# A change to a kernel

A Trainium2 kernel in raw Bass. Each change is traced through the code before it is run; then its result is given, and at the end why.

## The inputs

From the reference program:

~~~python
D_MODEL = 1024
BATCH = 1
SEQ = 256
DEPTH = 2
BLOCK = 128
NORM_EPS = 1e-6
SWA_WINDOW = 128
SWA_HEADS = 4
SWA_KV_HEADS = 2
SWA_HEAD_DIM = 64
CONV_WIDTH = 256
CONV_K = 3
MLA_HEADS = 4
MLA_Q_RANK = 256
MLA_KV_RANK = 128
MLA_NOPE_DIM = 64
MLA_ROPE_DIM = 32
MLA_V_DIM = 64
ROPE_THETA = 10000.0
SB_HEADS = 4
SB_HEAD_DIM = 64
GROUP_WIDTH = 256
N_GROUPS = 4
D_MIX = GROUP_WIDTH * N_GROUPS
A_Q = SWA_HEADS * SWA_HEAD_DIM
A_KV = SWA_KV_HEADS * SWA_HEAD_DIM
SB_W = SB_HEADS * SB_HEAD_DIM
IN_SIZES = (A_Q, A_KV, A_KV,
            CONV_WIDTH, CONV_WIDTH, CONV_WIDTH,
            MLA_Q_RANK, MLA_KV_RANK, MLA_ROPE_DIM,
            SB_W, SB_W, SB_W,
            D_MIX)
D_IN = int(sum(IN_SIZES))
SPLIT_IDX = [int(v) for v in np.cumsum(IN_SIZES)[:-1]]
N_META = 16
DN_HEADS = 4
DN_DK = 128
DN_DV = 128
DN_KEY = DN_HEADS * DN_DK
DN_VAL = DN_HEADS * DN_DV
CONV_W = 4
CHUNK = 64
SA_HEADS = 8
SA_DH = 64
SA_W = SA_HEADS * SA_DH
IDX_HEADS = 8
IDX_DH = 64
K_MAX = 256
def setup_inputs(seed=0):
    out = dict(first_inputs(seed))
    for name, value in second_inputs(seed + 1).items():
        if name != "x":
            out[name + "_2"] = value
    return out
def setup_inputs(seed=0):
    import zlib
    import numpy as np
    out = dict(_drawn_inputs(seed))
    spreads = {}
    factors = {'attn_sinks': 2.828,
     'conv_b': 4.582,
     'mla_q_norm': 2.947,
     'dn_norm_g_2': 8.0,
     'b_grp_2': 8.0,
     'b_rtr_2': 7.144}
    for name, (base, spread) in spreads.items():
        noise = np.random.default_rng([zlib.crc32(name.encode()), seed]).standard_normal(out[name].shape)
        drawn = base * np.exp(spread * noise) if base else spread * noise
        out[name] = __import__('jax').numpy.asarray(drawn.astype(out[name].dtype))
    for name, factor in factors.items():
        out[name] = (out[name] * factor).astype(out[name].dtype)
    return out
~~~

## The kernel

This version passes the check below. Parts that the changes do not touch are left out, as marked.

~~~python
from contextlib import ExitStack
import numpy as np
import concourse.bass as bass
# ... lines 4 to 9 stand in the diff
P = 128
D = 1024
KC = D // P
SEQ = 256
META = 16
T = SEQ + META
LAYERS = 2
COL = [0, META, META + P]
# ... lines 18 to 21 left out
ONCE = (9, 10)
LASTING = (11, 12)
ALL_SLOTS = 13
SLOT = 2048
CEN_AT, ONCE_AT, APART = 6464, 10336, 3136
MQ, MKV, MKR, SV, DV, SQ, SK, DQ, DK, CB, CC, CX, GATE = 0, 2, 3, 4, 5, 7, 9, 10, 12, 14, 16, 18, 20
# ... lines 28 to 41 left out
EXPERTS = 32
GROUPS = 4
D_EXP = 256
PAIRS = EXPERTS // 2
PER_GROUP = EXPERTS // GROUPS
PAIRS_A_GROUP = PER_GROUP // 2
GROUP_SLOTS = P
EXPERT_SLOTS = GROUP_SLOTS // 2
CROWD = GROUP_SLOTS
NO_ROW = 4096
SENT = GROUPS - 1
ITEMS_MIX2 = ITEMS_P2 + ITEMS_WO
PAIR_ITEMS = 6
ITEMS_MOE = PAIR_ITEMS * PAIRS
# ... lines 56 to 60 left out
    after = {3: [("latent_sums",)], 5: [("latent_q",)], 6: [("latent_k",)], 7: [("latent_v",), ("latent_rot",)],
             8: [("tokens",)], 9: [("scores", 0)], 10: [("scores", 1)], 11: [("turn", 0)], 12: [("weigh", 0), ("scores", 2)],
             13: [("turn", 1)], 14: [("weigh", 1), ("scores", 3)], 15: [("turn", 2), ("square", 0)], 16: [("weigh", 2), ("norm", 0)],
             17: [("turn", 3)], 18: [("weigh", 3), ("square", 1)], 19: [("norm", 1), ("stick_z",)],
             20: [("stick_soft",), ("conv", 0)], 21: [("conv", 1)], 22: [("stick_sums",)], 23: [("square", 2)],
             24: [("stick_probs",)], 25: [("stick_out",), ("norm", 2), ("square", 3)], 26: [("norm", 3)]}
# ... lines 67 to 152 left out
def diagonal(t):
    w = min(ROWS[t], HALF)
    return [slice(b, b + w) for b in range(0, ROWS[t], w)]
# ... lines 156 to 165 left out
    at = 0
# ... lines 167 to 174 left out
NP1 = _columns(P1, [("w_uq", 2 * 384), ("w_ukv", 512), ("g_post", D)])
NP2 = _columns(P2, [("br", 36), ("wr", KC * 36), ("ln1_g", D), ("ln1_b", D), ("ln2_g", D), ("ln2_b", D)])
NLEV = 6
HALF = P // 2
# ... lines 179 to 185 stand in the diff
    def put(name, a, rows=slice(None)):
        lo, hi = CONSTS[name]
        c[rows, lo:hi] = np.asarray(a, np.float32).reshape(-1, hi - lo)
    p, f = np.arange(P)[:, None], np.arange(P)[None, :]
    put("ident", p == f)
    put("ones", np.ones((P, P)))
    put("tri", p >= f)
    put("upper", np.where(f >= p, 0.0, NEG))
    put("strict", f > p)
    causal = np.where(f <= p, 0.0, NEG)
    put("swa_mask", np.concatenate([np.where(f > p, 0.0, NEG), causal], 1))
    put("mla_mask", np.concatenate([0.0 * causal, causal], 1))
    pc, fc = np.arange(P)[:, None] % HALF, np.arange(HALF)[None, :]
    put("ident_c", pc == fc)
    put("lev_u", (pc // 2 == fc // 2) & (pc % 2 < 1) & (fc % 2 >= 1))
# ... lines 201 to 204 left out
    put("lev_l", np.concatenate(lev, 1))
    rot = np.zeros((P, P))
# ... lines 207 to 210 left out
    put("rot", rot)
    r96 = np.zeros((P, 32))
# ... lines 213 to 215 left out
    put("rot96", r96)
    half = np.float32(10000.0) ** (-np.arange(16, dtype=np.float32) / np.float32(16))
    put("freq", np.tile(half, 8)[:, None])
    inv = np.float32(1.0) / (np.float32(10000.0) ** (np.arange(0, 64, 2, dtype=np.float32) / np.float32(64)))
    ang = (np.arange(T, dtype=np.float32)[:, None] * inv[None, :]).astype(np.float32)
    put("cos", np.tile(np.cos(ang).T, (4, 1)))
    put("sin", np.tile(np.sin(ang).T, (4, 1)))
    sel = np.zeros((P, 4 * P))
    selb = np.zeros((P, 4 * P))
    for h in range(4):
        sel[h, h * P:(h + 1) * P] = 1.0
        selb[32 + h, h * P:(h + 1) * P] = 1.0
    put("sel", sel)
    put("selb", selb)
    key = np.arange(T)[None, :]
# ... lines 231 to 240 stand in the diff
    return c
class Linked:
    def __init__(self, eng, own):
        self.eng, self.own, self.n = eng, own, {}
# ... lines 245 to 249 left out
def moe_order():
    order = [("up", 0, h, e) for h in range(2) for e in range(2)]
    for i in range(1, PAIRS + 1):
        if i < PAIRS:
# ... lines 254 to 256 left out
class Ring:
    def __init__(self):
        self.slot, self.landed, self.after = {}, {}, {}
        self.count, self.last = {}, {}
        mixers = 0
        for blk, n in ((1, ITEMS1), (2, ITEMS_MIX2)):
            for l in range(LAYERS):
# ... lines 264 to 266 left out
                if blk == 2:
                    own = [self.slot[2, l, i] for i in range(ITEMS_P2 - 2, ITEMS_MIX2)]
                    rest = [*range(SLOTS, SLOTS + MORE_SLOTS), *own[2:], *LASTING]
                    places = own[0:2] + list(ONCE) + rest
                    cycle = own[0:2] + list(ONCE[:1]) + rest
                    while len(places) < len(moe_order()):
                        places += cycle
                    for j, (kind, i, h, e) in enumerate(moe_order()):
                        if kind == "up":
                            freed = ("up_used", 2 * PAIRS * l + 2 * i + h + 1)
                        else:
                            freed = ("down_used", PAIRS * l + i + 1)
# ... lines 279 to 283 left out
        self.after[item] = self.last.get(slot)
        self.last[slot] = freed
def program(nc, A, out):
    with ExitStack() as ctx:
        def sb(name, *shape):
            return ctx.enter_context(nc.sbuf_tensor(name, [P, *shape], F32))
        layer_sems = []
        def sem(name):
            return ctx.enter_context(nc.semaphore(name))
# ... lines 293 to 295 left out
        ring = sb("ring", SLOTS, SLOT)
        projT = sb("projT", N2, T)
        res = sb("res", 3, D)
        hT = sb("hT", KC, T)
        prm = sb("prm", max(NP1, NP2))
        few = sb("few_now", NF)
        cst = sb("cst", NC_)
        cosT = sb("cosT", SEQ)[:, :]
# ... lines 304 to 311 stand in the diff
        comb_dram = nc.dram_tensor("comb_dram", (EXPERTS, T), F32, kind="Internal").ap()
        items = Ring()
        def more(at, *shape):
            n = int(np.prod(shape))
            v = arena[:, at:at + n]
            if len(shape) == 2:
                v = v.rearrange("p (a b) -> p a b", b=shape[1])
            if len(shape) == 3:
# ... lines 320 to 325 stand in the diff
        ident, ones, tri = const("ident"), const("ones"), const("tri")
        few_all = const("few")
        slot_in = [sem(f"slot_in{i}") for i in range(ALL_SLOTS)]
        ring_used = sem("ring_used")
# ... lines 330 to 347 left out
        rows_fetched = sem("rows_fetched")
# ... lines 349 to 377 left out
        names_2 = [
                 "gates_in", "gates_log_ready", "decay_sums_ready", "gate_rows_done", "gate_rows_copied",
# ... lines 380 to 385 left out
                 "state_step_done", "state_ready", "z_sigmoid_ready", "delta_squares",
                 "delta_rms_ready", "delta_gated", "rope_ready", "index_done",
                 "index_relu_ready", "index_summed"]
        names_3 = [
# ... lines 390 to 396 stand in the diff
                 "group_sums_copied", "experts_back", "group_tokens_ready",
                 ]
        in_place_of = {"all_turned": "pair_gathered", "all_cleared": "pair_sigmoid_ready", "all_stored": "pair_tokens_copied",
# ... lines 400 to 406 stand in the diff
        def s(n):
            return S[n]
        def place_of(slot):
            if slot < SLOTS:
                return ring[:, slot, :]
            if slot in ONCE:
                return arena[:, ONCE_AT + SLOT * (slot - ONCE[0]):ONCE_AT + SLOT * (slot - ONCE[0] + 1)]
            if slot == LASTING[0]:
                return prm[:, NP2 - 4 * D:NP2 - 2 * D]
            at = (NQ if slot == SLOTS + 2 else AQ) * T + (slot - SLOTS) % 2 * SLOT
            return projT.rearrange("p c t -> p (c t)")[:, at:at + SLOT]
# ... lines 418 to 430 left out
        block = ctx.enter_context(nc.Block())
# ... lines 432 to 465 left out
        def _(sp):
            freed_by = {"ring_used": ring_used, "up_used": up_used, "down_used": down_used}
            def load(item, src):
# ... lines 469 to 472 left out
                sp.dma_start(halves_of(slot), src if len(src.shape) == 3 else src.rearrange("p (f n) -> p f n", f=2))\
# ... lines 474 to 542 left out
        def blocks3(i, small_i, second=0):
            own = slice(256 * second, 256 * second + 256)
# ... lines 545 to 552 left out
        assert a3 <= 20 * T
# ... lines 554 to 564 left out
        upw, ad = more(ad, 2, SLOT)
        downw, ad = more(ad, SLOT)
        rtmp, _ = more(ONCE_AT + len(ONCE) * SLOT, T)
# ... lines 568 to 570 left out
        masks = [const("mla_mask")[:, P:2 * P], projT[:, NV + 2, :], projT[:, NV + 3, :]]
# ... lines 572 to 580 left out
        rstd = small[:, 0:4]
        ssum = small[:, 4:8]
        mx = small[:, 8:16]
        rsum = small[:, 16:24]
        sinkn = small[:, 24:32]
        eps6 = small[:, 32:33]
        eps5 = small[:, 33:34]
        nega = small[:, 34:35]
        lnm = small[:, 36:40]
        kdf = small[:, 120:132]
        neg_e = small[:, 48:60]
        max8 = small[:, 60:68]
        ssq = small[:, 68:72]
        wi = small[:, 72:96]
        elast = small[:, 96:108]
        ecol = small[:, 108:120]
# ... lines 597 to 612 stand in the diff
        chosen_rows = [late_rows[:, 0], hT.rearrange("p k n -> p (k n)")[:, 0:D], late_rows[:, 1]]
        flag = ctx.enter_context(nc.sbuf_tensor("flag", [P, 1], I32))
        def branch(eng):
            eng.wait_ge(s("crowded_ready"), 1)
# ... lines 617 to 621 left out
        def bc(ap, n, axis):
            shape = list(ap.shape)
            shape.insert(axis, n)
            return ap.unsqueeze(axis).broadcast_to(shape)
# ... lines 626 to 631 left out
        def job_qk(job, h):
            t = job[1]
            first, nk, _ = job_keys(job)
            qc = slice(COL[t], COL[t] + ROWS[t])
            kcols = slice(first, first + nk)
            r = slice(64 * (h % 2), 64 * (h % 2) + 64)
            if job[0] == "swa":
                r = slice(64 * (h // 2), 64 * (h // 2) + 64)
# ... lines 640 to 656 left out
        def job_scores(job):
            rows, nk = ROWS[job[1]], job_keys(job)[1]
            return halves(0, nk)[0:rows]
# ... lines 660 to 686 left out
        def pe_turn(pe, jobs, j):
            job = jobs[j]
            rows = ROWS[job[1]]
            first, _, tiles = job_keys(job)
# ... lines 691 to 694 left out
            for kt in tiles:
                c0 = COL[kt] - first
                for h in range(4):
                    tr = pe.transpose(ps[0:ROWS[kt], turned_bank(job, kt), h * rows:(h + 1) * rows],
                                      sbuf[0:rows, j % 2, score_place(job, h), c0:c0 + ROWS[kt]], ident[0:rows, 0:rows])
            tr.then_inc(s("probs_turned"), 1)
        def pe_weigh(pe, jobs, j):
            job = jobs[j]
            rows = ROWS[job[1]]
# ... lines 704 to 715 left out
        def vec_mask(v, V, jobs, j):
            job = jobs[j]
            rows = ROWS[job[1]]
            _, nk, _ = job_keys(job)
# ... lines 720 to 732 left out
        def act_exp(a, L, jobs, j):
            job = jobs[j]
            rows = ROWS[job[1]]
            _, nk, _ = job_keys(job)
# ... lines 737 to 745 left out
        def vec_norm(v, V, jobs, j):
            job = jobs[j]
            rows = ROWS[job[1]]
            _, nk, _ = job_keys(job)
# ... lines 750 to 756 left out
        def act_turned(a, L, jobs, j):
            job = jobs[j]
            rows = ROWS[job[1]]
# ... lines 760 to 764 left out
        def act_out(a, L, jobs, j):
            job = jobs[j]
            rows = ROWS[job[1]]
# ... lines 768 to 784 left out
        def _(pe):
# ... lines 786 to 799 left out
            def head_turn(b, t, src):
                n = ROWS[t]
                banks = head_banks(b, t)
                for half in range(len(banks)):
# ... lines 804 to 813 left out
                    for k in range(KC // len(banks)):
                        c = 4 * half + k
                        tr = pe.transpose(ps[:, banks[half], n * k:n * k + n], src[0:n, c * P:(c + 1) * P], ident[0:n, 0:n])
                    tr.then_inc(head_turned, 1)
# ... lines 818 to 847 left out
            for k in range(KC):
                if k >= 4:
                    pe.wait_ge(head_act if k % 2 else head_vec, k // 2 - 1)
                for t in range(2):
                    tr = pe.transpose(ps[:, k % 4, t * P:(t + 1) * P], xn[:, t, k * P:(k + 1) * P], ident)
                tr.then_inc(head_turned, 1)
            for l in range(LAYERS):
# ... lines 855 to 861 left out
                for step in mixer_order_1():
# ... lines 863 to 898 left out
                    elif kind == "tokens":
                        pe.wait_ge(s("latent_v_copied"), 1)
                        pe.wait_ge(s("projection_copied"), DV + 2)
                        for t in range(2):
                            cs = slice(COL[t + 1], COL[t + 1] + P)
                            pe.transpose(ps[:, 4, t * P:(t + 1) * P], projT[:, SV, cs], ident)
                            for c in range(2):
                                tr = pe.transpose(ps[:, 0, (2 * t + c) * P:(2 * t + c + 1) * P], projT[:, DV + c, cs],
                                                  ident)
                        tr.then_inc(s("values_turned"), 1)
# ... lines 909 to 953 left out
            for l in range(LAYERS):
# ... lines 955 to 960 left out
                def router_turn(p, t):
                    n = ROWS[t]
                    for half in range(2):
# ... lines 964 to 970 left out
                        tr.then_inc(s("router_in_turned"), 1)
# ... lines 972 to 1010 left out
                for step in steps(l):
# ... lines 1012 to 1028 left out
                    elif kind == "gate_columns":
# ... lines 1030 to 1032 left out
                        tr.then_inc(s("gate_cols_done"), 1)
# ... lines 1034 to 1043 left out
                    elif kind == "tokens":
# ... lines 1045 to 1048 left out
                        tr.then_inc(s("seven_written"), 1)
# ... lines 1050 to 1091 left out
                    elif kind == "a_turn":
# ... lines 1093 to 1099 left out
                        if c < META_JOB:
                            for t in (1, 2):
                                for kt, (k0, kn) in enumerate(KEY_TILES[0:t + 1]):
                                    for h in range(2):
                                        b, at = (2 + t, (2 * kt + h) * P) if kt < 2 else (2, h * P)
                                        tr = pe.transpose(ps[0:kn, b, at:at + P], s2[:, t - 1, h, k0:k0 + kn], ident)
                        else:
                            for i in range(2 * HEAD_PAIRS):
                                tr = pe.transpose(ps[0:META, 3, META * i:META * (i + 1)], s0[0:META, i, :],
                                                  ident[0:META, 0:META])
                        tr.then_inc(s("probs_turned"), 1)
# ... lines 1111 to 1143 left out
                    if kind == "keys":
# ... lines 1145 to 1147 left out
                        for h in range(4):
                            tr = pe.transpose(ps[0:n, bx, h * P:(h + 1) * P], cv[:, h, cs], ident)
                        tr.then_inc(s("delta_keys_turned"), 1)
# ... lines 1151 to 1162 left out
                    elif kind == "values_in":
                        pe.wait_ge(s("conv_silu_ready"), 12)
                        for h in range(4):
                            tr = pe.transpose(ps[0:n, 7, h * P:(h + 1) * P], cv[:, 8 + h, cs], ident)
                        tr.then_inc(s("seven_written"), 1)
                    elif kind == "lower":
# ... lines 1169 to 1171 left out
                        for h in range(4):
                            for r in diagonal(t):
                                tr = pe.matmul(ps[r, by, h * w:(h + 1) * w], uT[t][r, h, r], ident[r, r], start=True, stop=True)
                        if t:
                            low, high = diagonal(t)
                            pe.wait_ge(s("delta_keys_copied"), upper_made["keys", t])
                            for h in range(4):
                                tr = pe.matmul(ps[high, bx, h * w:(h + 1) * w], uT[t][low, h, high], ident[low, low],
                                               start=True, stop=True)
                        tr.then_inc(s("lower_done"), 1)
                    elif kind == "level_p":
# ... lines 1183 to 1191 left out
                        for h in range(4):
                            if t and i == levels(t) - 1:
                                low, high = diagonal(t)
# ... lines 1195 to 1264 left out
                def turn_group(g):
                    if g:
                        pe.wait_ge(s("group_selected"), g + 1)
                        pe.wait_ge(s("pair_rows_copied"), 2 * (PAIRS_A_GROUP * g - 3))
                    if g == GROUPS - 1:
                        for t in tiles:
                            n = ROWS[t]
                            tr = pe.transpose(ps[:, 4, COL[t]:COL[t] + n], xsel[0:n, t, :], ident[0:n, 0:n])
                        tr.then_inc(s("group_turned"), 1)
# ... lines 1274 to 1281 left out
                    mm.then_inc(s("group_places_in"), 1)
# ... lines 1283 to 1286 left out
                for t in tiles:
                    for u in range(t0, t + 1):
                        m = ROWS[u]
                        mm = pe.matmul(ps[:, 7, 32 * t:32 * t + 32], const("strict" if u == t else "ones")[0:m, :],
# ... lines 1291 to 1299 left out
                def expert_all(i, e):
# ... lines 1301 to 1312 left out
                    for d in range(KC):
                        if d >= 4:
                            pe.wait_ge(s("all_summed"), n * KC + (d - 3 + KC))
# ... lines 1316 to 1319 left out
                    pe.wait_ge(s("all_summed"), n * KC + 2 * KC)
                def experts_all():
                    drain()
                    pe.wait_ge(s("all_lined"), 1)
                    for t in tiles:
                        tr = pe.transpose(ps[0:EXPERTS, 7, COL[t]:COL[t] + ROWS[t]], lg[0:ROWS[t], t, 320:352],
                                          ident[0:ROWS[t], 0:ROWS[t]])
                    tr.then_inc(s("all_turned"), 1)
                    pe.wait_ge(s("all_copied"), 1)
                    with pe.Fori(0, PAIRS) as i:
                        for e in range(2):
                            expert_all(i, e)
                    for t in norm_order(l):
                        for d in range(KC):
# ... lines 1334 to 1337 left out
                            tr = pe.matmul(o, yacc[:, d, COL[t]:COL[t] + ROWS[t]], ident, start=True, stop=True)
                            if d == KC - 1 or d == 3 and t == 2:
                                tr.then_inc(s("experts_back"), 1)
                def up_half(i, h):
                    w = [expert_in(pe, ("up", l, i, h, e)) for e in range(2)]
                    pe.wait_ge(s("pair_tokens_copied"), copies_of(i) - (h == 0))
                    if h == 0 and i:
                        pe.wait_ge(s("pair_hidden_ready"), i)
# ... lines 1346 to 1351 left out
                def turn(i):
                    pe.wait_ge(s("pair_hidden_ready"), i + 1)
                    for f in range(2):
                        tr = pe.transpose(ps[:, 1, P * f:P * (f + 1)], xh[:, P * f:P * (f + 1)], ident)
                    tr.then_inc(s("pair_hidden_turned"), 1)
                def down(i):
                    w = [expert_in(pe, ("down", l, i, 0, e)) for e in range(2)]
                    pe.wait_ge(s("pair_hidden_copied"), i + 1)
# ... lines 1360 to 1385 stand in the diff
                                       psel[:, 2 * q:2 * q + 2, :], start=True, stop=True)
                        if k % 4 == 3:
                            mm.then_inc(s("pair_gathered"), 1)
# ... lines 1389 to 1407 stand in the diff
                    if q == 0:
                        pe.wait_ge(s("pairs_turned_copied"), g + 1)
                        if g:
# ... lines 1411 to 1418 stand in the diff
                    gather_pair(0)
# ... lines 1420 to 1425 stand in the diff
                            add_up(i - 2)
                        if q == 1:
                            turn_pairs(g)
                        if q == 2 and g + 1 < GROUPS:
                            turn_group(g + 1)
                        up_half(i, 1)
                        if i % 2 and i + 1 < PAIRS:
# ... lines 1433 to 1437 left out
                        elif i % 2 and i + 1 < PAIRS:
                            gather_two(i + 1, 1)
                    def back(t):
                        for half in range(2):
                            pe.wait_ge(s("group_sums_copied"), 2 * (GROUPS - 1) + half + 1)
                            mm = pe.matmul(ps[0:ROWS[t], 2 * t + half, :], xselT[:, COL[t]:COL[t] + ROWS[t]],
# ... lines 1444 to 1446 left out
                    turn(PAIRS - 1)
                    add_up(PAIRS - 2)
                    down(PAIRS - 1)
                    add_up(PAIRS - 1)
                    back(1)
                    if t0 == 0:
                        for q in range(4):
                            mm = pe.matmul(ps[32 * q:32 * q + META, 0, 0:256], xselT[:, 0:META],
# ... lines 1455 to 1470 left out
        def _(a):
# ... lines 1472 to 1601 left out
            for l in range(LAYERS):
# ... lines 1603 to 1610 left out
                for step in steps(l):
# ... lines 1612 to 1620 left out
                    elif kind == "gates":
                        a.wait_ge(s("gates_in"), 1)
# ... lines 1623 to 1661 left out
                    elif kind == "lower":
# ... lines 1663 to 1668 left out
                        if t:
                            high = diagonal(t)[1]
# ... lines 1671 to 1712 left out
                    elif kind == "index":
                        _, t, q = step
# ... lines 1715 to 1762 left out
                for norm in range(2):
# ... lines 1764 to 1807 left out
                    def expert_all(i, e):
                        n = i * 2 + e
                        a.wait_ge(s("all_summed"), n * KC + KC)
# ... lines 1811 to 1820 left out
                    def experts_all():
                        a.wait_ge(s("all_copied"), 1)
                        a.wait_ge(rows_fetched, 16 * (GROUPS * l + 1))
# ... lines 1824 to 1829 left out
                    def tokens_in(i):
                        for half in range(2):
                            a.wait_ge(s("pair_gathered"), copies_of(i) - 1 + half)
# ... lines 1833 to 1840 left out
                    def turned_in():
                        a.wait_ge(s("group_turned"), 1)
                        a.activation(xselT[:, COL[t0]:T], ps[:, 4, COL[t0]:T], ACT.Copy)\
                            .then_inc(s("group_turned_copied"), 1)
                    def gate_sigmoid(i):
                        a.wait_ge(up_used, 2 * PAIRS * l + 2 * i + 2)
                        if i:
                            a.wait_ge(s("pair_hidden_ready"), i)
# ... lines 1849 to 1883 left out
        def _(v):
# ... lines 1885 to 2031 left out
            for l in range(LAYERS):
# ... lines 2033 to 2043 left out
                for step in steps(l):
# ... lines 2045 to 2051 left out
                        V(v.tensor_copy(gsm[64:72, :], projT[64:72, SM, :]), s("gates_in"))
# ... lines 2053 to 2110 left out
                    elif kind == "index":
                        _, t, q = step
                        nk = COL[t] + ROWS[t]
                        v.wait_ge(s("index_relu_ready"), 4 * (t - 1) + q + 1)
                        for h in range(2):
                            w = wi[:, 8 * t + 2 * q + h:8 * t + 2 * q + h + 1]
                            x = rl[:, 2 * (q % 2) + h, 0:nk]
                            if q == 0 and h == 0:
                                caus = const("caus" if t == 1 else "caus2")[:, 0:nk]
# ... lines 2120 to 2220 left out
                    elif kind == "level_q":
# ... lines 2222 to 2226 left out
                        if t and last:
                            low, high = diagonal(t)
# ... lines 2229 to 2295 left out
                desc = bc(const("desc"), nt, 1)
# ... lines 2297 to 2305 left out
                def select(g):
                    for t in tiles:
                        n = ROWS[t]
                        ins = v.tensor_scalar(xsel[0:n, t, :], const("slots")[0:n], lg[0:n, t, 384 + g:385 + g], None,
                                              ALU.is_equal)
                    ins.then_inc(s("group_selected"), 1)
                    v.wait_ge(s("group_selected"), g + 1)
# ... lines 2313 to 2320 left out
                for k in range(2):
# ... lines 2322 to 2325 left out
                    V(v.tensor_tensor(c(320, 32), c(320, 32), desc, ALU.mult))
# ... lines 2327 to 2335 left out
                V(v.tensor_tensor(c(99, 1), c(98, 1), c(96, 1), ALU.subtract), s("choices_ready"))
                V(v.tensor_reduce(mx[:, 1:2], lg[:, 2, 388:392], AX, ALU.max))
                codes = const("row_codes").rearrange("p (t r) -> p t r", r=2)[:, t0:, :]
                V(v.tensor_tensor(c(320, 32), c(352, 32), bc(codes[:, :, 0], 32, 2), ALU.mult))
# ... lines 2340 to 2356 left out
                V(v.scalar_tensor_tensor(out=mx[:, 0:1], in0=mx[:, 0:1], scalar=float(GROUP_SLOTS // EXPERT_SLOTS),
# ... lines 2358 to 2360 left out
                def expert_all(i, e):
# ... lines 2362 to 2375 left out
                    for d in range(KC):
                        v.wait_ge(s("all_down_done"), n * KC + (d + 1))
                        v.tensor_tensor(yacc[:, d, :], yacc[:, d, :], ps[:, 4 + d % 4, 0:T], ALU.add)\
                            .then_inc(s("all_summed"), 1)
                    v.wait_ge(s("all_summed"), n * KC + 2 * KC)
                def experts_all():
                    v.tensor_tensor(c(320, 32), c(132, 32), c(196, 32), ALU.add).then_inc(s("all_lined"), 1)
                    v.wait_ge(s("all_turned"), 1)
                    v.wait_ge(rows_fetched, 16 * (GROUPS * l + 1))
                    v.memset(yacc, 0.0).then_inc(s("all_cleared"), 1)
                    v.wait_ge(s("all_cleared"), 1)
                    v.tensor_copy(combT[0:EXPERTS], ps[0:EXPERTS, 7, 0:T]).then_inc(s("all_copied"), 1)
                    v.sem_inc(s("all_summed"), KC)
                    with v.Fori(0, PAIRS) as i:
# ... lines 2390 to 2393 left out
                    VA(v.tensor_scalar(group_tokens, const("slots")[:, 0:GROUPS], 0.0, float(NO_ROW), ALU.mult, ALU.add))
                    v.sem_inc(s("group_tokens_ready"), GROUPS - 1)
                    v.sem_inc(s("group_sums_copied"), 2 * SENT)
                    chosen_added(VA)
                VP = Linked(v, s("pair_vec_order"))
# ... lines 2399 to 2405 stand in the diff
                    if g == 0:
                        return
# ... lines 2408 to 2432 stand in the diff
                        v.wait_ge(sums_sent, 16 * (SENT * l + g))
                    v.tensor_copy(xy[:, 0:512], ps[:, 6, :]).then_inc(s("group_sums_copied"), 1)
                def chosen_added(VC):
                    v.wait_ge(chosen_in, 16 * (3 * l + nt))
                    for t in norm_order(l):
                        n = ROWS[t]
# ... lines 2439 to 2446 stand in the diff
                            if g:
                                sums_in(g - 1)
# ... lines 2449 to 2461 stand in the diff
                select_pairs(0)
                crowded = branch(v)
                with v.If(crowded < 1):
# ... lines 2465 to 2480 left out
        def _(g):
# ... lines 2482 to 2498 left out
            def send(l, group):
                g.wait_ge(s("group_sums_copied"), 2 * group + 2)
                if group:
                    g.wait_ge(sums_sent, 16 * (SENT * l + group))
                elif l == 0:
                    g.wait_ge(zeros_out, 16 * LAYERS)
                g.indirect_dma_start(chosen[l], bass.IndirectOffsetOnAxis(ap=group_tokens[:, group:group + 1], axis=0),
                                     xy, None, bounds_check=T - 1, oob_is_err=False).then_inc(sums_sent, 16)
            for l in range(LAYERS):
                G = Linked(g, s("pool_order"))
                levl = const("lev_l").rearrange("p (i m) -> p i m", m=HALF)
                for step in order:
# ... lines 2511 to 2520 left out
                    if step[0] == "lower" and t:
                        low, high = diagonal(t)
                        G(g.memset(yF[t][high, :, low], 0.0))
                    G(g.tensor_tensor(lS[t][0:n], lT[t][0:n], bc(levl[0:n, i, 0:min(n, HALF)], 4, 1), ALU.mult),
# ... lines 2525 to 2531 left out
                for group in range(GROUPS):
                    g.wait_ge(s("group_tokens_ready"), group + 1)
                    if group == 0:
                        g.wait_ge(rows_stored, 16 * (3 * l + len(tiles_of(l))))
                    if GROUPS * l + group:
                        g.wait_ge(rows_fetched, 16 * (GROUPS * l + group))
                    g.indirect_dma_start(xrows, None, normed_rows,
                                         bass.IndirectOffsetOnAxis(ap=group_tokens[:, group:group + 1], axis=0),
                                         bounds_check=T - 1, oob_is_err=False).then_inc(rows_fetched, 16)
# ... lines 2541 to 2548 left out
def _ins(inputs):
# ... lines 2550 to 2571 left out
    def rows(v):
# ... lines 2573 to 2611 left out
~~~

## The check

Each version is built for the chip and then run in the instruction-level simulator with its race detector on. The run must end, and the outputs must be finite and agree with the reference within bounds. A version can fail by a data race, a semaphore race, a deadlock, NaN or inf, wrong values, a read of memory that it has not written, or a refusal by the build. The simulator fills memory that was never written with NaN and refuses most reads of bytes that still belong to an earlier tile. The race detector takes semaphore waits and drains, with what follows from them, as order. Queue order serves between TensorE's matmuls and transposes, except in the row-tile case below; on another engine it does not order a compute instruction's write after an earlier compute instruction's read, whatever the distance. It also counts as data races, when nothing orders them, two engines on one PSUM bank and 32-partition quadrant, reads included; two matmuls from different row tiles of one tiling mode into one bank and quadrant; and two Pool instructions in which different Q7 cores both read or both write the same 16 partitions, the cores being counted from each operand's start partition. A wait on an engine's compute instruction covers its earlier compute instructions. Most reads of SBUF or PSUM bytes last written under another tensor's name are refused, padding included.

## Change 1, to the kernel above

~~~diff
--- before.py
+++ after.py
@@ -4,6 +4,7 @@
 from concourse import mybir
 F32 = mybir.dt.float32
 I32 = mybir.dt.int32
+F32R = mybir.dt.float32r
 ALU = mybir.AluOpType
 ACT = mybir.ActivationFunctionType
 AX = mybir.AxisListType.X
@@ -179,7 +180,7 @@
 NC_ = _columns(CONSTS, [("ident", P), ("ones", P), ("freq", 1), ("few", 2 * LAYERS * NF), ("tri", P), ("upper", P), ("strict", P),
                         ("swa_mask", 2 * P), ("mla_mask", 2 * P), ("ident_c", HALF), ("lev_u", HALF), ("lev_l", NLEV * HALF),
                         ("rot", P), ("rot96", 32), ("cos", T), ("sin", T),
-                        ("sel", 4 * P), ("selb", 4 * P), ("caus", T), ("caus2", T), ("desc", 32), ("sel2", 2 * P),
+                        ("sel", 4 * P), ("selb", 4 * P), ("caus", T), ("caus2", T), ("desc", 32),
                         ("slots", GROUP_SLOTS), ("row_codes", 6)])
 def constants():
     c = np.zeros((P, NC_), np.float32)
@@ -231,10 +232,6 @@
     put("caus", np.where(key <= META + p, 0.0, NEG))
     put("caus2", np.where(key <= META + P + p, 0.0, NEG))
     put("desc", np.broadcast_to(np.arange(32, 0, -1), (P, 32)))
-    sel2 = np.zeros((P, 2 * P))
-    sel2[0, :P] = 1.0
-    sel2[1, P:] = 1.0
-    put("sel2", sel2)
     codes = [NO_ROW - (COL[t] + T * r + np.arange(P)) for t in range(3) for r in range(2)]
     put("row_codes", np.stack(codes, 1))
     put("slots", np.broadcast_to(np.arange(1, GROUP_SLOTS + 1), (P, GROUP_SLOTS)))
@@ -304,8 +301,11 @@
         sinT = sb("sinT", SEQ)[:, :]
         small = sb("small", 160)
         AR = 15136
+        arena_at = -(-nc.sbuf_base // 32) * 32
         arena = sb("arena", AR)
+        assert nc.sbuf_base == arena_at + 4 * AR
         posi = ctx.enter_context(nc.sbuf_tensor("posi", [P, SEQ], I32))
+        rows_high = ctx.enter_context(nc.sbuf_tensor("rows_high", [P, D], F32R))[:, :]
         ps = ctx.enter_context(nc.psum_tensor("ps", [P, 8, 512], F32))
         chosen = [nc.dram_tensor(f"chosen_{l}", (T, D), F32, kind="Internal").ap() for l in range(LAYERS)]
         normed_rows = nc.dram_tensor("normed_rows", (T, D), F32, kind="Internal").ap()
@@ -320,6 +320,8 @@
                 v = v.rearrange("p (a b c) -> p a b c", b=shape[1], c=shape[2])
             assert at + n <= AR, at + n
             return v, at + n
+        def halved(name, at, *shape):
+            return nc.alloc_sbuf_tensor_at(name, [P, *shape], F32R, offset=arena_at + 4 * at)
         def const(name):
             lo, hi = CONSTS[name]
             return cst[:, lo:hi]
@@ -390,7 +392,8 @@
                  "router_order", "choice_order", "meta_copied", "router_in_turned", "router_in_copied", "choices_ready", "choice_exps_ready",
                  "routing_ready", "crowded_ready", "logits_done", "groups_chosen", "slots_counted",
                  "experts_chosen", "places_counted", "group_selected", "group_rows_done",
-                 "group_turned", "group_turned_copied", "group_places_in", "pairs_selected", "pairs_weighed",
+                 "group_turned", "group_turned_copied", "group_places_in", "pairs_selected", "pair_gates_done",
+                 "pair_gates_copied", "rows_split",
                  "pairs_turned", "pairs_turned_copied", "pair_gathered", "pair_tokens_copied", "pair_sigmoid_ready",
                  "pair_hidden_ready", "pair_hidden_turned", "pair_hidden_copied", "pair_down_done",
                  "pair_rows_copied", "pair_summed", "pair_act_order", "pair_vec_order",
@@ -400,7 +403,7 @@
                        "all_order": "pair_hidden_ready", "all_up_in": "pair_hidden_turned", "all_down_in": "pair_hidden_copied",
                        "all_up_done": "pair_down_done", "all_exps_ready": "pair_summed", "all_hidden_ready": "pairs_turned",
                        "all_down_done": "pairs_turned_copied", "all_added": "pair_act_order",
-                       "all_lined": "pairs_weighed", "all_copied": "group_turned", "all_summed": "group_turned_copied"}
+                       "all_lined": "pair_gates_done", "all_copied": "group_turned", "all_summed": "group_turned_copied"}
         S = {n: lsem(n) for n in names + names_2 + names_3}
         S |= {n: S[other] for n, other in zip(names_1, names_2)}
         S |= {n: S[other] for n, other in in_place_of.items()}
@@ -597,16 +600,20 @@
         xy, ax = more(room, D)
         xselT, ax = more(ax, T)
         xsel, ax = more(ax, 3, P)
+        rows_low = halved("rows_low", ax, D)[:, :]
         xrows, ax = more(ax, D)
         xplaces, ax = more(ax, 3 * PER_GROUP)
+        psel_r = halved("psel_r", ax, PER_GROUP, EXPERT_SLOTS)[:, :, :]
         psel, ax = more(ax, PER_GROUP, EXPERT_SLOTS)
-        pselw, ax = more(ax, PER_GROUP, EXPERT_SLOTS)
-        pselT, ax = more(ax, PAIRS_A_GROUP, P)
+        pselT = halved("pselT", ax, PAIRS_A_GROUP, P)[:, :, :]
+        ax += PAIRS_A_GROUP * P
         xg, ax = more(ax, KC, 2, P)
         xe, ax = more(ax, 256)
         xh, ax = more(ax, 256)
         xhT, ax = more(ax, 2, P)
-        xo, ax = more(ax, 2, D)
+        xo = halved("xo", ax, 2, D)[:, :, :]
+        ax += 2 * D
+        slot_gates = small[:, 132:140].rearrange("p (b q) -> p b q", b=2)
         group_tokens = posi[:, 0:GROUPS]
         late_rows, al = more(AR - 2 * D, 2, D)
         assert ax <= ONCE_AT
@@ -1360,26 +1367,30 @@
                     if i:
                         pe.wait_ge(s("pair_rows_copied"), 2 * i)
                     if i % PAIRS_A_GROUP == 1 and i + PAIRS_A_GROUP < PAIRS:
-                        pe.wait_ge(s("pairs_selected"), i // PAIRS_A_GROUP + 2)
+                        gate_slots(i // PAIRS_A_GROUP + 1)
                     if i == PAIRS_A_GROUP * (GROUPS - 2) + 1:
                         pe.wait_ge(s("group_turned_copied"), 1)
                     for half in range(2):
+                        if half == 1 and (i == 0 or i % PAIRS_A_GROUP == 1 and i + PAIRS_A_GROUP < PAIRS):
+                            pe.wait_ge(s("pair_gates_copied"), 1 if i == 0 else i // PAIRS_A_GROUP + 2)
                         for f in range(2):
                             for e in range(2):
                                 mm = pe.matmul(ps[64 * e:64 * e + 64, 4 + half, :], xhT[:, f, 64 * e:64 * e + 64],
                                                w[e][:, f, 512 * half:512 * half + 512],
                                                start=(f == 0), stop=(f == 1))
                         mm.then_inc(s("pair_down_done"), 1)
-                def rows_ready(i):
-                    group = i // PAIRS_A_GROUP
-                    if i % PAIRS_A_GROUP:
-                        return
-                    pe.wait_ge(s("pairs_selected"), group + 1)
-                    pe.wait_ge(rows_fetched, 16 * (GROUPS * l + group + 1))
+                def gate_slots(g):
+                    pe.wait_ge(s("pairs_selected"), g + 1)
+                    for q in range(PAIRS_A_GROUP):
+                        mm = pe.matmul(ps[:, 5, 32 + PER_GROUP * q:32 + PER_GROUP * (q + 1)], psel[:, 2 * q:2 * q + 2, :],
+                                       xplaces[:, PER_GROUP:2 * PER_GROUP], start=True, stop=True)
+                    mm.then_inc(s("pair_gates_done"), 1)
                 def gather_pair(i):
                     q = i % PAIRS_A_GROUP
-                    rows_ready(i)
-                    if i:
+                    if i == 0:
+                        pe.wait_ge(s("pairs_selected"), 1)
+                        pe.wait_ge(rows_fetched, 16 * (GROUPS * l + 1))
+                    else:
                         pe.wait_ge(s("pair_tokens_copied"), copies_of(i - 1))
                     for k in range(KC):
                         mm = pe.matmul(ps[:, 2 + k // 4, (k % 4) * P:(k % 4 + 1) * P], xrows[:, k * P:(k + 1) * P],
@@ -1389,19 +1400,21 @@
                 def gather_two(i, half):
                     q = i % PAIRS_A_GROUP
                     if half == 0:
-                        rows_ready(i)
+                        pe.wait_ge(s("pairs_selected"), i // PAIRS_A_GROUP + 1)
+                        pe.wait_ge(s("rows_split"), i // PAIRS_A_GROUP + 1)
                         if q == 2:
                             pe.wait_ge(s("pairs_turned_copied"), i // PAIRS_A_GROUP + 1)
                     pe.wait_ge(s("pair_tokens_copied"), copies_of(i - 1) + half)
                     for k in range(4):
-                        mm = pe.matmul(ps[:, 2 + k // 2, (k % 2) * 2 * P:(k % 2 + 1) * 2 * P],
-                                       xrows[:, (4 * half + k) * P:(4 * half + k + 1) * P], psel[:, 2 * q:2 * q + 4, :],
-                                       start=True, stop=True)
+                        c = slice((4 * half + k) * P, (4 * half + k + 1) * P)
+                        for part, rows in enumerate((rows_high, rows_low)):
+                            mm = pe.matmul(ps[:, 2 + k // 2, (k % 2) * 2 * P:(k % 2 + 1) * 2 * P], rows[:, c],
+                                           psel_r[:, 2 * q:2 * q + 4, :], start=(part == 0), stop=(part == 1))
                     mm.then_inc(s("pair_gathered"), 1)
                 def turn_pairs(g):
-                    pe.wait_ge(s("pairs_weighed"), g + 1)
+                    pe.wait_ge(s("pairs_selected"), g + 1)
                     for q in range(PAIRS_A_GROUP):
-                        tr = pe.transpose(ps[:, 2, P * q:P * (q + 1)], pselw[:, 2 * q:2 * q + 2, :], ident)
+                        tr = pe.transpose(ps[:, 2, P * q:P * (q + 1)], psel[:, 2 * q:2 * q + 2, :], ident)
                     tr.then_inc(s("pairs_turned"), 1)
                 def add_up(i):
                     g, q = i // PAIRS_A_GROUP, i % PAIRS_A_GROUP
@@ -1411,8 +1424,10 @@
                             pe.wait_ge(s("group_sums_copied"), 2 * g)
                     for half in range(2):
                         pe.wait_ge(s("pair_rows_copied"), 2 * i + half + 1)
-                        mm = pe.matmul(ps[:, 6 + half, :], pselT[:, q, :], xo[:, i % 2, 512 * half:512 * half + 512],
-                                       start=(q == 0), stop=(q == PAIRS_A_GROUP - 1))
+                        for part in range(2):
+                            mm = pe.matmul(ps[:, 6 + half, :], pselT[:, q, :],
+                                           xo[:, part, 512 * half:512 * half + 512], start=(q == 0 and part == 0),
+                                           stop=(q == PAIRS_A_GROUP - 1 and part == 1))
                         if q == PAIRS_A_GROUP - 1:
                             mm.then_inc(s("pair_summed"), 1)
                 def experts_grouped():
@@ -1420,6 +1435,8 @@
                     for i in range(PAIRS):
                         g, q = i // PAIRS_A_GROUP, i % PAIRS_A_GROUP
                         up_half(i, 0)
+                        if i == 0:
+                            gate_slots(0)
                         if i:
                             turn(i - 1)
                         if i > 1:
@@ -2399,7 +2416,7 @@
                 def select_pairs(g):
                     v.wait_ge(s("group_places_in"), g + 1)
                     VP(v.tensor_copy(xplaces, ps[:, 5, 0:3 * PER_GROUP]))
-                    v.tensor_tensor(psel, bc(const("slots")[:, 0:EXPERT_SLOTS], PER_GROUP, 1),
+                    v.tensor_tensor(psel_r, bc(const("slots")[:, 0:EXPERT_SLOTS], PER_GROUP, 1),
                                     bc(xplaces[:, 0:PER_GROUP], EXPERT_SLOTS, 2), ALU.is_equal)\
                         .then_inc(s("pairs_selected"), 1)
                     v.wait_ge(s("pairs_selected"), g + 1)
@@ -2408,25 +2425,36 @@
                     VP(v.tensor_reduce(mx[:, 0:1], xplaces[:, 2 * PER_GROUP:3 * PER_GROUP], AX, ALU.add))
                     VP(v.tensor_scalar(group_tokens[:, g:g + 1], mx[:, 0:1], -0.5, float(NO_ROW - T // 2), ALU.mult, ALU.add),
                        s("group_tokens_ready"))
-                def weigh_pairs(g):
-                    v.wait_ge(s("pairs_selected"), g + 1)
-                    v.tensor_tensor(pselw, psel, bc(xplaces[:, PER_GROUP:2 * PER_GROUP], EXPERT_SLOTS, 2), ALU.mult)\
-                        .then_inc(s("pairs_weighed"), 1)
+                def gates_in(g):
+                    v.wait_ge(s("pair_gates_done"), g + 1)
+                    for e in range(2):
+                        r = slice(64 * e, 64 * e + 64)
+                        mine = ps[r, 5, 32 + e:32 + e + (PER_GROUP + 2) * (PAIRS_A_GROUP - 1) + 1:PER_GROUP + 2]
+                        VP(v.tensor_copy(slot_gates[r, g % 2, :], mine), s("pair_gates_copied") if e else None)
+                def split_rows(g):
+                    v.wait_ge(rows_fetched, 16 * (GROUPS * l + g + 1))
+                    if g == 0:
+                        v.wait_ge(s("pair_gathered"), 4)
+                    VP(v.tensor_copy(rows_high, xrows))
+                    v.tensor_tensor(rows_low, xrows, rows_high, ALU.subtract).then_inc(s("rows_split"), 1)
                 def pairs_in(g):
                     v.wait_ge(s("pairs_turned"), g + 1)
                     v.tensor_copy(pselT.rearrange("p q n -> p (q n)"), ps[:, 2, :])\
                         .then_inc(s("pairs_turned_copied"), 1)
                 def hidden(i):
                     v.wait_ge(s("pair_sigmoid_ready"), i + 1)
+                    g, q = i // PAIRS_A_GROUP, i % PAIRS_A_GROUP
                     VP(v.tensor_tensor(xh, xe, ps[:, 0, 0:256], ALU.mult))
-                    v.tensor_tensor(xh, xh, ps[:, 0, 256:512], ALU.mult).then_inc(s("pair_hidden_ready"), 1)
+                    v.scalar_tensor_tensor(out=xh, in0=xh, scalar=slot_gates[:, g % 2, q:q + 1], in1=ps[:, 0, 256:512],
+                                           op0=ALU.mult, op1=ALU.mult).then_inc(s("pair_hidden_ready"), 1)
                 def rows_out(i):
                     for half in range(2):
                         v.wait_ge(s("pair_down_done"), 2 * i + half + 1)
                         if half == 1:
                             v.sem_inc(down_used, 1)
-                        x = xo[:, i % 2, 512 * half:512 * half + 512]
-                        v.tensor_copy(x, ps[:, 4 + half, :]).then_inc(s("pair_rows_copied"), 1)
+                        high, low = (xo[:, part, 512 * half:512 * half + 512] for part in range(2))
+                        VP(v.tensor_copy(high, ps[:, 4 + half, :]))
+                        v.tensor_tensor(low, ps[:, 4 + half, :], high, ALU.subtract).then_inc(s("pair_rows_copied"), 1)
                 def sums_in(g):
                     v.wait_ge(s("pair_summed"), 2 * g + 1)
                     if SENT * l + g:
@@ -2439,8 +2467,8 @@
                         VC(v.scalar_tensor_tensor(out=res[0:n, t, :], in0=res[0:n, t, :], scalar=ALPHA,
                                                   in1=chosen_rows[t][0:n], op0=ALU.mult, op1=ALU.add))
                 def experts_grouped():
-                    weigh_pairs(0)
                     select(1)
+                    gates_in(0)
                     for i in range(PAIRS):
                         g, q = i // PAIRS_A_GROUP, i % PAIRS_A_GROUP
                         if q == 1:
@@ -2449,13 +2477,16 @@
                             pairs_in(g)
                         if q == 2 and g + 1 < GROUPS:
                             select_pairs(g + 1)
+                            gates_in(g + 1)
+                        if q == 3 and g + 1 < GROUPS:
+                            split_rows(g + 1)
                         hidden(i)
+                        if i == 0:
+                            split_rows(0)
                         if i:
                             rows_out(i - 1)
-                        if q == 2 and g + 1 < GROUPS:
-                            weigh_pairs(g + 1)
-                            if g + 2 < GROUPS:
-                                select(g + 2)
+                        if q == 2 and g + 2 < GROUPS:
+                            select(g + 2)
                     chosen_added(VP)
                     rows_out(PAIRS - 1)
                     sums_in(GROUPS - 1)
~~~

### Trace

1. The diff, hunk by hunk.
- `F32R` is defined; the constant `sel2` is dropped, so later columns of `cst` move down by 256.
- `arena_at` is computed and asserted; a new tensor `rows_high` [128, 1024] float32r takes 4 KiB a partition.
- `halved` places a new float32r tensor name over arena bytes.
- Semaphores: `pairs_weighed` goes; `pair_gates_done`, `pair_gates_copied`, `rows_split` come; `all_lined` aliases `pair_gates_done`.
- Layout: `rows_low` lies on the bytes of `xrows`, `psel_r` on `psel`; `pselw` goes; `pselT` and `xo` exist only under new names; `slot_gates` is `small[:, 132:140]`.
- PE: `down` calls `gate_slots` (bank 5, columns 32 to 63); `gather_pair` waits inline; `gather_two` reads `rows_high`, `rows_low`, `psel_r`; `turn_pairs` reads `psel`; `add_up` reads both parts of `xo`.
- Vector: `select_pairs` writes `psel_r`; `gates_in` and `split_rows` replace `weigh_pairs`; `hidden` scales by the gate; `rows_out` writes high and low.

2. Layout and space. `rows_low = halved("rows_low", ax, D)` is taken before `xrows, ax = more(ax, D)`, so both cover the same 4096 bytes a partition. `psel_r = halved("psel_r", ax, ...)` precedes `psel, ax = more(ax, ...)`: 8 × 64 × 4 = 2048 shared bytes. `psel` and `xrows` are views of the tensor named `arena`; `psel_r` and `rows_low` are tensors of their own. `ax` ends 512 elements lower, so `ax <= ONCE_AT` holds. SBUF gains 4096 bytes and `cst` loses 1024; the total cannot be formed from the printed lines. `small[:, 132:140]` starts where `kdf` (120:132) ends and fits in 160.

3. Operands. The `gather_two` matmuls write 256 fp32 columns of bank 2 or 3 with both inputs float32r; `add_up` writes 512 columns, one bank. Each new Vector instruction takes at most one tensor input from PSUM: `tensor_tensor(low, ps[...], high, ...)` and the `scalar_tensor_tensor` with `in1=ps[:, 0, 256:512]`. Its SBUF input `xh` and pointer scalar both start at partition 0. Whether the builder accepts a Vector write of float32r, and a float32r second input to `tensor_tensor`, the Trainium skill does not say; this stays open as a risk of refusal.

4. Who writes the `psel` bytes, and under which name? The only printed writer after the change is
`v.tensor_tensor(psel_r, bc(const("slots")...), ..., ALU.is_equal).then_inc(s("pairs_selected"), 1)`.
`select_pairs(0)` runs before `crowded = branch(v)`, so `pairs_selected` reaches 1 with the 2048 bytes last written as `psel_r`. The readers are:
- `gather_pair`: `psel[:, 2 * q:2 * q + 2, :]`, unchanged, under `arena`;
- `gate_slots`: `psel[:, 2 * q:2 * q + 2, :]`, under `arena`;
- `turn_pairs`: `pe.transpose(..., psel[:, 2 * q:2 * q + 2, :], ident)`, under `arena`;
- `gather_two`: `psel_r[...]`, under its writer's name.

`experts_grouped` on PE opens with `gather_pair(0)`. It waits for `pairs_selected` ≥ 1 and `rows_fetched` ≥ 16 (l = 0), then issues k = 0: stationary `xrows[:, 0:128]`, moving `psel[:, 0:2, :]`. The wait orders the read after the write, so no race exists. The moving operand, however, names `arena`, and its 512 bytes a partition were last written as `psel_r`; no instruction rewrites them through `psel` in between. The check refuses most reads of bytes last written under another tensor's name. This read meets that rule.

5. Is that branch taken? 256 to 272 tokens spread over 4 groups give about 64 to 68 a group against `GROUP_SLOTS` = 128, and each expert has 64 slots. The router biases are scaled by 8 and 7.144, which can crowd a layer. The flag computation is partly left out. If both layers were crowded, only `experts_all` would run and step 4 would not be met; one uncrowded layer suffices for it.

6. The `xrows` bytes. The Pool indirect DMA writes `xrows` with `bounds_check=T - 1, oob_is_err=False`, so empty slots are skipped. `split_rows(0)` reads `xrows` and writes `rows_low` in place. The fetch for group 1 then renews only the occupied slots. `split_rows(1)`, at i = 3, does `tensor_copy(rows_high, xrows)` over all 128 partitions. Whether that is a second read of the same kind, later than step 4, stays open. The place of some `gather_two` calls is left out, so whether the waits ahead of the fetch of group 1 cover their `rows_low` reads stays open.

7. Do the new waits deadlock? Vector: `select(1)`, `gates_in(0)` waits `pair_gates_done` ≥ 1. PE: `gather_pair(0)`, `up_half(0, 0)`, `gate_slots(0)`, which needs only `pairs_selected` ≥ 1 and gives the increment. `up_half(0, 0)` waits on ScalarE copies, not on Vector. For group 1: Vector at i = 2 runs `select_pairs(1)` then `gates_in(1)`, waiting for 2. PE gives it in `down(1)` (1 % 4 == 1, 5 < 16), after `pair_hidden_copied` ≥ 2 and `pair_rows_copied` ≥ 2; Vector issued `hidden(1)` and `rows_out(0)` at i = 1. `down(5)` and `down(9)` give 3 and 4; `down(13)` fails 17 < 16, matching four `gates_in` calls. `split_rows(0)` waits `pair_gathered` ≥ 4, two `gather_pair` calls; the call for pair 1 is left out.

8. Bank 5. `gate_slots(g)` writes it after `pairs_selected` ≥ g + 1, which covers the earlier Vector copy into `xplaces`. In `down(1)` the earlier reader `rows_out(0)` is covered by `pair_rows_copied` ≥ 2. Half 1 of `down(0)` waits `pair_gates_copied` ≥ 1, half 1 of `down(1)` waits ≥ 2, `down(9)` waits ≥ 4; each matches the count after `gates_in`. The gate columns read are 32 + e + 10q = 32 + 8q + (2q + e), the diagonal wanted, and the last is 63.

9. `xo` lost its double buffering. `rows_out(i)` overwrites both parts after `pair_down_done` ≥ 2i + half + 1. The reader of the old rows is `add_up(i - 1)`. The tail shows `add_up(PAIRS - 2)` ahead of `down(PAIRS - 1)`; in the loop `add_up(i - 2)` runs in trip i, and the position of `down(i - 1)` is left out. With the tail's order, the wait on `down` covers the earlier `add_up`.

10. `slot_gates` alternates on g % 2. `gates_in(2)` at i = 6 overwrites slot 0, last read by `hidden(3)`; Vector's wait on `pair_gates_done` ≥ 3 follows `down(5)`, which follows `turn(5)` and its wait `pair_hidden_ready` ≥ 6. That orders the write.

11. Weighing. A build refusal over float32r or space would come first, but nothing printed shows it. The read in step 4 is ordered, independent of schedule, and is the first PE instruction of the grouped branch; it precedes the read of step 6 and any race over `xrows` or `xo`. The forecast is a refused read of `psel` bytes that were last written as `psel_r`, in `gather_pair(0)` of the first uncrowded layer.

Verdict before the run: it reads memory that it has not written, or goes out of bounds (chance of passing: 30 in 100).

### Result

The version read memory that it had not written, or went out of bounds.

~~~text
RuntimeError: Attempt to read data for sbuf tensor arena (id: 16) accessed memory that's potentially conflicting with
  - psel_r_596 (line 324, 
~~~

## Trying a fix

Step 4 found it: the read named arena (id: 16) meets psel_r_596, the name allocated at line 324; the message is cut there. Repair: own bytes for psel_r, with psel moved into pselw's freed room, and a float32 write of psel. The patch also clears xrows under arena.

~~~diff
--- before.py
+++ after.py
@@ -605,4 +605,5 @@
         xplaces, ax = more(ax, 3 * PER_GROUP)
         psel_r = halved("psel_r", ax, PER_GROUP, EXPERT_SLOTS)[:, :, :]
+        ax += PER_GROUP * EXPERT_SLOTS
         psel, ax = more(ax, PER_GROUP, EXPERT_SLOTS)
         pselT = halved("pselT", ax, PAIRS_A_GROUP, P)[:, :, :]
@@ -2417,4 +2418,6 @@
                     v.wait_ge(s("group_places_in"), g + 1)
                     VP(v.tensor_copy(xplaces, ps[:, 5, 0:3 * PER_GROUP]))
+                    v.tensor_tensor(psel, bc(const("slots")[:, 0:EXPERT_SLOTS], PER_GROUP, 1),
+                                    bc(xplaces[:, 0:PER_GROUP], EXPERT_SLOTS, 2), ALU.is_equal)
                     v.tensor_tensor(psel_r, bc(const("slots")[:, 0:EXPERT_SLOTS], PER_GROUP, 1),
                                     bc(xplaces[:, 0:PER_GROUP], EXPERT_SLOTS, 2), ALU.is_equal)\
@@ -2423,4 +2426,5 @@
                     if g == 0:
                         return
+                    VP(v.memset(xrows, 0.0))
                     VP(v.tensor_reduce(mx[:, 0:1], xplaces[:, 2 * PER_GROUP:3 * PER_GROUP], AX, ALU.add))
                     VP(v.tensor_scalar(group_tokens[:, g:g + 1], mx[:, 0:1], -0.5, float(NO_ROW - T // 2), ALU.mult, ALU.add),
@@ -2488,4 +2492,6 @@
                         if q == 2 and g + 2 < GROUPS:
                             select(g + 2)
+                        if i == PAIRS - 2:
+                            VP(v.memset(xrows, 0.0))
                     chosen_added(VP)
                     rows_out(PAIRS - 1)
~~~

Readers of psel now meet bytes written as arena, and pairs_selected covers both selector writes. The extra 512 elements return ax to its old end. Each memset follows the last gather_two of its group and precedes the next fetch, so empty slots hold zeros. Left-out layer 1 code may still read padding last named xo, pselT or psel_r, and the unprinted place of gather_pair(1) could matter; passing is somewhat likelier than not. Chance of passing: 62 in 100.

The patched version passed the check.

The passing run confirms that the patched version no longer meets the refused read; it was not run on a chip. The patch only quiets the check: `psel` and `psel_r` have separate bytes, each written under its own name, and every matmul and transpose gets the same 0/1 selection as before. It gives up the 512 elements that `pselw` freed and adds a Vector write to each `select_pairs` call, besides the clears. The clears of `xrows`, whose place after `gather_two` rests partly on left-out lines, were not tested alone.

## Why change 1 failed

The deciding rule is the check's: most reads of bytes last written under another tensor's name are refused. In the original kernel the reads in `gather_pair` were safe because `select_pairs` wrote through `psel` itself.

By the code only the checker objects: the `pairs_selected` wait orders these reads after the write, and the bytes hold the intended 0/1 selection. A chip run of either version: not run.

The trace in hindsight. Step 4 decided it, with the right cause.

Settled: the build accepted the float32r operands and the space (steps 2, 3). The grouped branch was likely taken; step 5 rested on a guess, and the message names no instruction.

The second suspected fault, `rows_low` over `xrows` (step 6), keeps its shared bytes in the patched version, which clears `xrows` under `arena`; whether it fails alone was not run.

Steps 6, 7 and 9 rested partly on left-out lines. The patched version keeps the waits of step 7 and the unbuffered `xo` of step 9, which closes them for the simulator only.

To carry over. When a change lays a second tensor name over bytes that another tensor already covers, list every writer and reader of those bytes and confirm that each read uses the name of the last write; a correct semaphore wait alone does not satisfy this check.
